# A change to a kernel

A Trainium2 kernel in Tile. Each change is traced through the code before it is run; then its result is given, and at the end why.

## The inputs

From the reference program:

~~~python
D_MODEL = 1024
BATCH = 1
SEQ = 512
DEPTH = 1
MIX_W = D_MODEL
ATT_HEADS = 8
QK_NOPE = 64
QK_ROPE = 32
V_HEAD = 64
ATT_W = ATT_HEADS * V_HEAD
Q_RANK = D_MODEL // 2
KV_RANK = D_MODEL // 4
ROPE_THETA = 10000.0
Q_BLOCK = 128
CONV_CH = MIX_W - ATT_W
CONV_GROUPS = 8
CONV_K = 31
IN_W = Q_RANK + KV_RANK + QK_ROPE + 2 * CONV_CH
PEER_HEADS = 8
PEER_NKEYS = 128
PEER_EXPERTS = PEER_NKEYS * PEER_NKEYS
PEER_TOPK = 16
PEER_DK = 128
PEER_DK_HALF = PEER_DK // 2
PEER_BLOCK = 128
PLE_DIM = 256
EPS = 1e-6
kernel_name = "hymba_mla_conformer_peer_layer"
_drawn_inputs = setup_inputs
def setup_inputs(seed: int = 0) -> dict:
    key = jax.random.key(seed)
    ks = jax.random.split(key, 32)
    f = jnp.float32
    def nrm(k, shape, scale):
        return jax.random.normal(k, shape, f) * scale
    def gain(k, shape):
        return 1.0 + 0.02 * jax.random.normal(k, shape, f)
    L = DEPTH
    x = jax.random.normal(ks[0], (BATCH, SEQ, D_MODEL), f)
    p = jax.random.normal(ks[1], (DEPTH, BATCH, SEQ, PLE_DIM), f)
    offs = jax.random.randint(ks[2], (BATCH, 1), 0, 1024, dtype=jnp.int32)
    positions = offs + jnp.arange(SEQ, dtype=jnp.int32)[None, :]
    return {
        "x": x,
        "p": p,
        "positions": positions,
        "attn_norm": gain(ks[3], (L, D_MODEL)),
        "w_in": nrm(ks[4], (L, D_MODEL, IN_W), D_MODEL ** -0.5),
        "q_norm": gain(ks[5], (L, Q_RANK)),
        "w_uq": nrm(ks[6], (L, Q_RANK, ATT_HEADS * (QK_NOPE + QK_ROPE)), Q_RANK ** -0.5),
        "kv_norm": gain(ks[7], (L, KV_RANK)),
        "w_ukv": nrm(ks[8], (L, KV_RANK, ATT_HEADS * (QK_NOPE + V_HEAD)), KV_RANK ** -0.5),
        "conv_w": nrm(ks[9], (L, CONV_K, CONV_CH), CONV_K ** -0.5),
        "conv_b": nrm(ks[10], (L, CONV_CH), 0.02),
        "conv_ln_g": gain(ks[11], (L, CONV_CH)),
        "conv_ln_b": nrm(ks[12], (L, CONV_CH), 0.02),
        "attn_out_norm": gain(ks[13], (L, ATT_W)),
        "conv_out_norm": gain(ks[14], (L, CONV_CH)),
        "w_out": nrm(ks[15], (L, MIX_W, D_MODEL), MIX_W ** -0.5),
        "ffn_norm": gain(ks[16], (L, D_MODEL)),
        "peer_wq": nrm(ks[17], (L, D_MODEL, PEER_HEADS * PEER_DK), D_MODEL ** -0.5),
        "peer_keys": nrm(ks[18], (L, PEER_HEADS, 2, PEER_NKEYS, PEER_DK_HALF), PEER_DK_HALF ** -0.5),
        "peer_u": nrm(ks[19], (L, PEER_EXPERTS, D_MODEL), D_MODEL ** -0.5),
        "peer_v": nrm(ks[20], (L, PEER_EXPERTS, D_MODEL), (PEER_HEADS ** -0.5)),
        "pl_norm": gain(ks[21], (L, D_MODEL)),
        "pl_gate_w": nrm(ks[22], (L, D_MODEL, D_MODEL), D_MODEL ** -0.5),
        "pl_gate_b": nrm(ks[23], (L, D_MODEL), 0.02),
        "pl_proj": nrm(ks[24], (L, PLE_DIM, D_MODEL), PLE_DIM ** -0.5),
        "final_norm": gain(ks[25], (D_MODEL,)),
    }
def setup_inputs(seed=0):
    import zlib
    import numpy as np
    out = dict(_drawn_inputs(seed))
    spreads = {}
    factors = {'q_norm': 3.568,
     'kv_norm': 2.769,
     'conv_ln_g': 8.748,
     'conv_ln_b': 9.706,
     'attn_out_norm': 11.121,
     'conv_out_norm': 11.647,
     'ffn_norm': 10.704,
     'pl_norm': 64.0,
     'pl_gate_b': 64.0,
     'final_norm': 7.875}
    for name, (base, spread) in spreads.items():
        noise = np.random.default_rng([zlib.crc32(name.encode()), seed]).standard_normal(out[name].shape)
        drawn = base * np.exp(spread * noise) if base else spread * noise
        out[name] = __import__('jax').numpy.asarray(drawn.astype(out[name].dtype))
    for name, factor in factors.items():
        out[name] = (out[name] * factor).astype(out[name].dtype)
    return out
~~~

## The kernel

This version passes the check below. Parts that the changes do not touch are left out, as marked.

~~~python
import math
from contextlib import ExitStack
import concourse.bass as bass
import concourse.tile as tile
from concourse import mybir
from concourse.masks import make_identity
from concourse._compat import with_exitstack
F32 = mybir.dt.float32
F32R = mybir.dt.float32r
BF16 = mybir.dt.bfloat16
F16 = mybir.dt.float16
I32 = mybir.dt.int32
# ... lines 13 to 16 left out
PSUM = bass.MemoryType.PSUM
DRAM = bass.MemoryType.DRAM
P = 128
T = 512
NT = T // P
D = 1024
KD = D // P
QR = 512
KVR = 256
RP = 32
CC = 512
INW = QR + KVR + RP + 2 * CC
NH = 8
DN = 64
DV = 64
DQ = DN + RP
CK = 31
NK = 128
TOPK = 16
NSL = NH * TOPK
PLE = 256
EPS = 1e-6
NCAND = 80
TD = 3 * P
TCH = 16
NTC = TD // TCH
GCH = 8
RING = 17
AHEAD = 2
RBUF = 3
WBUF = 4
EARLY = 66
SPILL = EARLY - 15
GSC = 32768.0
OCH = 8
OG_ACT = 2
GBUF = 4
# ... lines 54 to 61 stand in the diff
         0.10000000149011612, 0.05623413249850273, 0.03162277489900589,
         0.017782794311642647, 0.009999999776482582, 0.005623413249850273,
         0.003162277629598975, 0.0017782794311642647, 0.0010000000474974513,
         0.000562341301701963, 0.0003162277571391314, 0.00017782794020604342]
TWO_PI = [6.28125, 0.00193023681640625, 5.066394805908203e-06, 3.968374517882012e-09]
INV_2PI = 0.15915493667125702
HALF_PI = 1.5707963705062866
MAGIC = 12582912.0
PI_LIM = 3.1415925
PV = {"attn_norm": (0, 8), "q_norm": (8, 4), "kv_norm": (12, 2), "conv_w": (14, 124),
      "conv_b": (138, 4), "mix_norm": (142, 8), "ffn_norm": (150, 8), "pl_norm": (158, 8)}
NPV = 166
@with_exitstack
def hymba_layer(ctx, tc, x, xT, p_t, pos, pvec, conv_ln_g, conv_ln_b, w_in, w_uq, w_ukv, w_out,
                ffn_norm, peer_wq, keys_t, u_tab, u_t, v_tab, gate_w, gate_b, proj_w, final_norm, out):
    nc = tc.nc
    const = ctx.enter_context(tc.tile_pool(name="const", bufs=1))
    stat = ctx.enter_context(tc.tile_pool(name="stat", bufs=4))
    identf = const.tile([P, P], F32, name="identf")
    make_identity(nc, identf)
    identb = const.tile([P, P], BF16, name="identb")
    nc.vector.tensor_copy(identb, identf)
    maskb = const.tile([P, P], BF16, name="maskb")
    nc.gpsimd.memset(maskb, 0.0)
    nc.gpsimd.affine_select(out=maskb, in_=maskb, pattern=[[-1, P]], compare_op=ALU.is_ge,
                            fill=-1e30, base=0, channel_multiplier=1)
    mhalf = const.tile([P, 1], F32, name="mhalf")
    nc.vector.memset(mhalf, -0.5)
    pv = const.tile([P, NPV], F32, name="pv")
    nc.sync.dma_start(pv, pvec)
    pos_i = const.tile([P, NT], I32, name="pos_i")
    nc.sync.dma_start(pos_i, pos)
    def gain(name, k):
        o, n = PV[name]
        return pv[:, o + k:o + k + 1]
    def rsqrt_mean(ss, n, name):
        v = stat.tile([P, 1], F32, name=name + "_v", tag="rs_v")
        nc.vector.tensor_scalar(v, ss, 1.0 / n, EPS, op0=ALU.mult, op1=ALU.add)
        r = stat.tile([P, 1], F32, name=name + "_r", tag=name)
        nc.gpsimd.tensor_tensor(r, v, mhalf, op=ALU.pow)
        return r
    def sumsq(src, width, junk_pool, name):
        ss = stat.tile([P, 1], F32, name=name, tag="ss")
        junk = junk_pool.tile([P, D], BF16, name="junk", tag="junk", bufs=1)
        nc.scalar.activation(junk[:, :width], src, AF.Square, accum_out=ss)
        return ss
    def split_hi(hi, src, g=None):
        if g is None:
            nc.scalar.activation(hi, src, AF.Copy)
        else:
            nc.scalar.activation(hi, src, AF.Copy, scale=g)
    def split_lo(lo, src, hi, g=None):
        nc.vector.scalar_tensor_tensor(lo, src, 1.0 if g is None else g, hi.bitcast(F32),
                                       op0=ALU.mult, op1=ALU.subtract)
    def split(hi, lo, src, g=None):
        split_hi(hi, src, g)
        split_lo(lo, src, hi, g)
    def mm3(ps, lh, ll, rh, rl, first, last):
        nc.tensor.matmul(ps, lh, rh, start=first, stop=False)
        nc.tensor.matmul(ps, lh, rl, start=False, stop=False)
        nc.tensor.matmul(ps, ll, rh, start=False, stop=last)
    mixp = ctx.enter_context(tc.tile_pool(name="mixp", bufs=1))
    wst = ctx.enter_context(tc.tile_pool(name="wst", bufs=RBUF))
    def rows(w, k, c0, c1):
        return w[k * P:(k + 2) * P, c0:c1].rearrange("(i p) n -> p i n", p=P)
    def wpair(srcs, n, gains):
        r = wst.tile([P, 2, 512], F32, name="wr2", tag="wr")
        hi = wst.tile([P, 2, 512], F32R, name="wh2", tag="wh", bufs=WBUF)
        lo = wst.tile([P, 2, 512], F32R, name="wl2", tag="wl", bufs=WBUF)
        o = 0
        for src in srcs:
            w = src.shape[-1]
            nc.sync.dma_start(r[:, :, o:o + w], src)
            o += w
        if gains is None:
            split(hi[:, :, :n], lo[:, :, :n], r[:, :, :n])
        else:
# ... lines 139 to 146 stand in the diff
            return psp.tile([P, 512], F32, name="bank", tag="bank")
        def bank4():
# ... lines 149 to 268 stand in the diff
            else:
                s = tmp.tile([P, NH, RP], F32, name="rsrc", tag="rsrc")
                s = s[:, :heads]
                nc.vector.tensor_scalar(s, src, scale, None, op0=ALU.mult)
            cb = cos_t[:, t:t + 1, :].to_broadcast([P, heads, 16])
            sb = sin_t[:, t:t + 1, :].to_broadcast([P, heads, 16])
            m = tmp.tile([P, NH, 16], F32, name="rm", tag="rm")
            m = m[:, :heads]
            m2 = tmp.tile([P, NH, 16], F32, name="rm2", tag="rm2")
            m2 = m2[:, :heads]
            x1, x2 = s[:, :, 0:16], s[:, :, 16:32]
            nc.vector.tensor_tensor(dst[:, :, 0:16], x1, cb, op=ALU.mult)
            nc.vector.tensor_tensor(m, x2, sb, op=ALU.mult)
            nc.vector.tensor_tensor(dst[:, :, 16:32], x2, cb, op=ALU.mult)
            nc.vector.tensor_tensor(m2, x1, sb, op=ALU.mult)
            nc.vector.tensor_tensor(dst[:, :, 0:16], dst[:, :, 0:16], m, op=ALU.subtract)
            nc.vector.tensor_tensor(dst[:, :, 16:32], dst[:, :, 16:32], m2, op=ALU.add)
        def tr_heads(src, h0, dst, t):
            pt = bank4()
            for j in range(4):
                nc.tensor.transpose(pt[:DQ, j], src[:, j], identf)
            nc.scalar.activation(dst[:DQ, h0:h0 + 4, t * P:(t + 1) * P], pt[:DQ], AF.Copy)
        kT = mid.tile([P, NH, T], F32, name="kT", tag="xh")
        vhl = mid.tile([P, NT, NH, 2, DV], F32R, name="vhl")
# ... lines 293 to 324 stand in the diff
            for c in range(4):
                nc.tensor.transpose(pt[:, c], src[:, c * P:(c + 1) * P], identf)
            split(hi[:, :, t * P:(t + 1) * P], lo[:, :, t * P:(t + 1) * P], pt)
        lng = mid.tile([P, CC], F32, name="lng")
        lnb = mid.tile([P, CC], F32, name="lnb")
        nc.sync.dma_start(lng, conv_ln_g.partition_broadcast(P))
        nc.sync.dma_start(lnb, conv_ln_b.partition_broadcast(P))
        def conv_branch(t):
            ct = bank4()
            for c in range(4):
                nc.tensor.transpose(ct[:, c], cacc[:, c, t * P:(t + 1) * P], identf)
            cf = ct.rearrange("p a b -> p (a b)")
            bs = stat.tile([P, 6], F32, name="bs", tag="bs")
            nc.vector.bn_stats(bs, cf)
            ba = stat.tile([P, 2], F32, name="ba", tag="ba")
# ... lines 340 to 350 stand in the diff
            rc = rsqrt_mean(sumsq(cn, CC, tmp, "ssc"), 4 * CC, "rc")
# ... lines 352 to 358 stand in the diff
            sp = bank()
            nc.tensor.matmul(sp[:, :nk], qT[:DQ, h, t * P:(t + 1) * P], kT[:DQ, h, :nk], start=True, stop=False)
            nc.tensor.matmul(sp[:, t * P:nk], identb, maskb, start=False, stop=True)
            mx = stat.tile([P, 1], F32, name="mx", tag="mx")
            nc.vector.tensor_reduce(mx, sp[:, :nk], axis=AX.X, op=ALU.max)
            nc.vector.tensor_scalar(mx, mx, -scale, None, op0=ALU.mult)
            pr = tmp.tile([P, 512], F32, name="prob", tag="f512", bufs=4)
            sm = stat.tile([P, 1], F32, name="sm", tag="sm")
            nc.scalar.activation(pr[:, :nk], sp[:, :nk], AF.Exp, bias=mx, scale=scale, accum_out=sm)
            rs = stat.tile([P, 1], F32, name="rs", tag="rs", bufs=6)
            nc.vector.reciprocal(rs, sm)
            return pr, rs
        def att_transpose(t, h, pr):
            pt = bank4()
            for j in range(t + 1):
                nc.tensor.transpose(pt[:, j], pr[:, j * P:(j + 1) * P], identf)
            ph = tmp.tile([P, 4, P], F32R, name="ph", tag="ph", bufs=3)
            pl = tmp.tile([P, 4, P], F32R, name="pl", tag="pl", bufs=3)
# ... lines 377 to 384 stand in the diff
                nc.tensor.matmul(av.rearrange("p a d -> p (a d)"), ph[:, j],
                                 vhl[:, j, h].rearrange("p a d -> p (a d)"), start=j == 0, stop=False)
                nc.tensor.matmul(av[:, 0], pl[:, j], vhl[:, j, h, 0], start=False, stop=j == t)
            nc.scalar.activation(att[:, h], av[:, 0], AF.Copy, scale=rs)
            nc.vector.scalar_tensor_tensor(att[:, h], av[:, 1], rs, att[:, h], op0=ALU.mult, op1=ALU.add)
            if h == NH - 1:
# ... lines 391 to 423 stand in the diff
    xnl = mixp.tile([P, KD, T], F32R, name="xnl", tag="mixl")
    dense = ExitStack()
    ps_a = dense.enter_context(tc.tile_pool(name="ps_a", bufs=2, space=PSUM))
    s8 = ExitStack()
    s8p = s8.enter_context(tc.tile_pool(name="s8p", bufs=4, side="right"))
    sc = [s8p.tile([P, 2 * NH, NK], F32, name=f"sc{t}", tag="s8") for t in range(NT)]
    with ExitStack() as fs:
        ps_mm = fs.enter_context(tc.tile_pool(name="ps_mm", bufs=4, space=PSUM))
        ps_tr = fs.enter_context(tc.tile_pool(name="ps_tr", bufs=2, space=PSUM))
        tmp = fs.enter_context(tc.tile_pool(name="tmp", bufs=2))
        mid = fs.enter_context(tc.tile_pool(name="mid", bufs=1))
        h1 = [acc0] + [mid.tile([P, D], F32, name=f"h1_{t}") for t in range(1, NT)]
        for t in range(NT):
            nc.sync.dma_start(h1[t], x[t * P:(t + 1) * P, :])
        for n in range(2):
            cs = slice(n * 512, (n + 1) * 512)
            ps = [ps_mm.tile([P, 512], F32, name="ops", tag="mm") for _ in range(NT)]
            for k2 in range(0, KD, 2):
                hi, lo = wpair([rows(w_out, k2, n * 512, n * 512 + 512)], 512,
                               [gain("mix_norm", k) for k in (k2, k2 + 1)])
                for i in range(2):
                    k = k2 + i
                    for t in range(NT):
                        mm3(ps[t], mixh[:, k, t * P:(t + 1) * P], mixl[:, k, t * P:(t + 1) * P], hi[:, i], lo[:, i],
# ... lines 448 to 471 stand in the diff
            if t:
                nc.sync.dma_start(hd[t], h1[t])
            rf = rsqrt_mean(sumsq(h1[t], D, tmp, "ssf"), D, "rf")
            xt = tmp.tile([P, D], F32, name="xt", tag="xt") if t else xn0
            nc.vector.scalar_tensor_tensor(xt, h1[t], rf, fng, op0=ALU.mult, op1=ALU.mult)
            for g in range(2):
                pt = ps_tr.tile([P, 4, P], F32, name="ttr", tag="tr")
                for c in range(4):
                    nc.tensor.transpose(pt[:, c], xt[:, (g * 4 + c) * P:(g * 4 + c + 1) * P], identf)
                split(xnh[:, g * 4:g * 4 + 4, t * P:(t + 1) * P], xnl[:, g * 4:g * 4 + 4, t * P:(t + 1) * P], pt)
        for g in range(2):
            kraw = mid.tile([P, 4, 2 * NK], F32, name="kraw", tag="kraw")
            nc.vector.memset(kraw, 0.0)
            nc.sync.dma_start(kraw[0:64, :, 0:NK], keys_t[0][:, g * 4:g * 4 + 4])
            nc.sync.dma_start(kraw[64:128, :, NK:], keys_t[1][:, g * 4:g * 4 + 4])
            kbh = mid.tile([P, 4, 2 * NK], F32R, name="kbh", tag="kbh")
            kbl = mid.tile([P, 4, 2 * NK], F32R, name="kbl", tag="kbl")
            split(kbh, kbl, kraw)
            qTh = mid.tile([P, 4, T], F32R, name="pqh", tag="pqh")
            qTl = mid.tile([P, 4, T], F32R, name="pql", tag="pql")
            ps = [ps_mm.tile([P, 512], F32, name="qps", tag="mm") for _ in range(4)]
            for k2 in range(0, KD, 2):
                hi, lo = wpair([rows(peer_wq, k2, g * 512, g * 512 + 512)], 512, None)
                for i in range(2):
                    k = k2 + i
                    for j in range(4):
                        mm3(ps[j], hi[:, i, j * P:(j + 1) * P], lo[:, i, j * P:(j + 1) * P], xnh[:, k], xnl[:, k],
                            k == 0, k == KD - 1)
            for j in range(4):
                split(qTh[:, j], qTl[:, j], ps[j])
            for t in (1, 2, 3, 0):
                for j in range(0, 4, 2):
                    h = g * 4 + j
                    ps = ps_mm.tile([P, 512], F32, name="sps", tag="mm")
                    for i in range(2):
                        mm3(ps[:, i * 256:(i + 1) * 256], qTh[:, j + i, t * P:(t + 1) * P],
                            qTl[:, j + i, t * P:(t + 1) * P], kbh[:, j + i], kbl[:, j + i], True, True)
                    nc.scalar.activation(sc[t][:, 2 * h:2 * h + 4].rearrange("p a n -> p (a n)"), ps, AF.Copy)
    acts = {}
    actp = dense.enter_context(tc.tile_pool(name="actp", bufs=RING))
    ready = {}
    def stage(key, src, shape):
        r = wst.tile(shape, F32, name="tr", tag="wr")
        nc.sync.dma_start(r, src)
        hi = wst.tile(shape, F32R, name="th", tag="wh", bufs=WBUF)
        lo = wst.tile(shape, F32R, name="tl", tag="wl", bufs=WBUF)
# ... lines 518 to 522 left out
    def dense_act(e):
        hi, lo = ready.pop(("A", e))
        ps = ps_a.tile([P, TD], F32, name="aps", tag="a")
# ... lines 526 to 533 left out
    gat = dense.enter_context(tc.tile_pool(name="gat", bufs=GBUF))
    gact = gat.tile([P, NSL], F32, name="gact", bufs=1)
    def gathered():
        for s in range(NSL):
# ... lines 538 to 540 left out
            junk = gat.tile([P, D], BF16, name="gj", tag="gj", bufs=1)
# ... lines 542 to 554 left out
    with ExitStack() as fs:
        ps_g = fs.enter_context(tc.tile_pool(name="ps_g", bufs=4, space=PSUM))
        ps_tr = fs.enter_context(tc.tile_pool(name="ps_tr", bufs=2, space=PSUM))
        tmp = fs.enter_context(tc.tile_pool(name="tmp", bufs=1))
        ohp = fs.enter_context(tc.tile_pool(name="ohp", bufs=2))
        mid = fs.enter_context(tc.tile_pool(name="mid", bufs=1))
# ... lines 561 to 563 left out
        def topk(t):
# ... lines 565 to 640 left out
            pt = ps_tr.tile([P, 4, P], F32, name="str", tag="tr")
# ... lines 642 to 653 left out
            for c in range(P // TCH):
                stg = s8p.tile([P, NK, TCH], F32, name="stg", tag="s8")
                for c0 in range(0, TCH, OCH):
                    cs = slice(c * TCH + c0, c * TCH + c0 + OCH)
# ... lines 658 to 665 left out
                    for q in range(OG_ACT):
                        nc.scalar.activation(og[:, 0, :, q], o2[:, :, q], AF.Copy,
                                             scale=gs[:, cs.start + q:cs.start + q + 1])
# ... lines 669 to 671 left out
                    for q in range(0, OCH, 4):
# ... lines 673 to 676 left out
                        nc.scalar.activation(stg[:, :, c0 + q:c0 + q + 4].rearrange("p n t -> p t n"), gp, AF.Copy,
                                             scale=1.0 / GSC)
# ... lines 679 to 697 left out
        for _ in rt:
            pass
    s8.close()
    with ExitStack() as fs:
# ... lines 702 to 726 left out
        def dense_out(e, first, last):
            hi, lo = ready.pop(("V", e))
            ch, cl = ready.pop(("C", e))
            for b in range(3):
                bs = slice(b * P, (b + 1) * P)
                for n in range(2):
                    cs = slice(n * 512, (n + 1) * 512)
# ... lines 734 to 745 left out
        units = []
# ... lines 747 to 751 left out
        def prep(u):
            kind, i = u
# ... lines 754 to 761 left out
        for j, (kind, i) in enumerate(units):
# ... lines 763 to 770 left out
        for _ in gu:
# ... lines 772 to 779 left out
        def head(t, pool, tag):
# ... lines 781 to 783 left out
            for g in range(2):
                pt = pool.tile([P, 512], F32, name="hst", tag=tag).rearrange("p (a b) -> p a b", a=4)
# ... lines 786 to 791 left out
        def gate_mm(ps, t, k, w):
            hi, lo = w[k // 2]
# ... lines 794 to 803 left out
        for b in range(3):
            for n in range(2):
                cs = slice(n * 512, (n + 1) * 512)
                nc.vector.tensor_tensor(hrow[b + 1][:, cs], vps[b][n], hrow[b + 1][:, cs], op=ALU.add)
        vst.close()
        with ExitStack() as ts:
            ps_t = ts.enter_context(tc.tile_pool(name="ps_t", bufs=6, space=PSUM))
# ... lines 811 to 817 left out
            def finish(t, n, ps):
                cs = slice(n * 512, (n + 1) * 512)
# ... lines 820 to 841 left out
            for t in range(1, NT):
                pl = ps_t.tile([P, 512], F32, name="gpl", tag="t")
# ... lines 844 to 847 left out
def kernel(x, p, positions, attn_norm, w_in, q_norm, w_uq, kv_norm, w_ukv, conv_w, conv_b, conv_ln_g,
# ... lines 849 to 875 left out
    for name, v in ins.items():
        a = A(v)
        arrays["in_" + name] = a
        args.append(nc.dram_tensor("in_" + name, a.shape, mybir.dt.from_np(a.dtype), kind="ExternalInput").ap())
    args.append(nc.dram_tensor("out_y", (T, D), F32, kind="ExternalOutput").ap())
# ... lines 881 to 884 left out
~~~

## The check

Each version is built for the chip and then run in the instruction-level simulator with its race detector on. The run must end, and the outputs must be finite and agree with the reference within bounds. A version can fail by a data race, a semaphore race, a deadlock, NaN or inf, wrong values, a read of memory that it has not written, or a refusal by the build. The simulator fills memory that was never written with NaN and refuses most reads of bytes that still belong to an earlier tile. Tile gives a tile its slot at its first write; tiles of one tag take their slots in the order in which the code first writes them, while other ready work may be reordered; a deadlock over slots is found when the kernel is built.

## Change 1, to the kernel above

~~~diff
--- before.py
+++ after.py
@@ -54,8 +54,12 @@
 G_EARLY = 40
 G_FROM = 20
 N_ROUTE = 231
-CONV_PE = (3,)
-LN_AT = 6
+CONV_PE = (1,)
+TAPS = (9, 7, 7, 0)
+FILL = (2.5, 2.0, 1.5, 1.0)
+LAG_T = 2
+LAG_V = 3
+LN_AT = 20
 W_PAIR = 4.3
 W_SOLO = 1.9
 FREQS = [1.0, 0.5623413324356079, 0.3162277638912201, 0.17782793939113617,
@@ -139,8 +143,11 @@
             for i in range(2):
                 split(hi[:, i, :n], lo[:, i, :n], r[:, i, :n], gains[i])
         return hi, lo
+    dram = ctx.enter_context(tc.tile_pool(name="dram", bufs=1, space=DRAM))
+    ppd = dram.tile([NT, P, D], F32, name="ppd")
     with ExitStack() as fs:
-        psp = fs.enter_context(tc.tile_pool(name="psp", bufs=8, space=PSUM))
+        psp = fs.enter_context(tc.tile_pool(name="psp", bufs=7, space=PSUM))
+        psc = fs.enter_context(tc.tile_pool(name="psc", bufs=1, space=PSUM))
         tmp = fs.enter_context(tc.tile_pool(name="tmp", bufs=2))
         mid = fs.enter_context(tc.tile_pool(name="mid", bufs=1))
         def bank():
@@ -149,120 +156,142 @@
             return bank().rearrange("p (a b) -> p a b", a=4)
         xh = mid.tile([P, KD, T], F32R, name="xh", tag="xh")
         xl = mid.tile([P, KD, T], F32R, name="xl", tag="xl")
+        rx = []
         def load_x(k):
             r = wst.tile([P, 2, 512], F32, name="xraw", tag="wr")
             nc.sync.dma_start(r, rows(xT, k, 0, T))
             for i in range(2):
                 split(xh[:, k + i], xl[:, k + i], r[:, i])
-        rx = []
-        def x_stats():
-            for t in range(NT):
-                xr = tmp.tile([P, D], F32, name="xr", tag="xr", bufs=1)
-                nc.sync.dma_start(xr, x[t * P:(t + 1) * P, :])
-                rx.append(rsqrt_mean(sumsq(xr, D, tmp, f"ssx{t}"), D, f"rx{t}"))
-        def project(w, kn, spans, gname, ah, al, consume, before=None):
+        def x_stats(t):
+            xr = wst.tile([P, D], F32, name="xr", tag="wr")
+            nc.sync.dma_start(xr, x[t * P:(t + 1) * P, :])
+            rx.append(rsqrt_mean(sumsq(xr, D, tmp, f"ssx{t}"), D, f"rx{t}"))
+        waiting = []
+        def flush():
+            while waiting:
+                waiting.pop(0)()
+        def project(w, spans, gname, consume, before=None, after=None):
             n = sum(b - a for a, b in spans)
             ps = [bank() for _ in range(NT)]
-            for k2 in range(0, kn, 2):
+            for k2 in range(0, KD, 2):
                 if before:
                     before(k2)
                 hi, lo = wpair([rows(w, k2, a, b) for a, b in spans], n, [gain(gname, k2), gain(gname, k2 + 1)])
                 for i in range(2):
                     k = k2 + i
                     for t in range(NT):
-                        mm3(ps[t][:, :n], ah[:, k, t * P:(t + 1) * P], al[:, k, t * P:(t + 1) * P],
-                            hi[:, i, :n], lo[:, i, :n], k == 0, k == kn - 1)
-            if before:
-                x_stats()
+                        mm3(ps[t][:, :n], xh[:, k, t * P:(t + 1) * P], xl[:, k, t * P:(t + 1) * P],
+                            hi[:, i, :n], lo[:, i, :n], k == 0, k == KD - 1)
+                flush()
+                if after:
+                    after(k2)
             for t in range(NT):
-                consume(t, ps[t][:, :n])
+                waiting.append(consume(t, ps[t][:, :n]))
+        sin_t = mid.tile([P, NT, 16], F32, name="sin_t")
+        cos_t = mid.tile([P, NT, 16], F32, name="cos_t")
+        def rotary_tables():
+            pos_f = mid.tile([P, NT], F32, name="pos_f")
+            nc.vector.tensor_copy(pos_f, pos_i)
+            ang = mid.tile([P, NT, 16], F32, name="ang")
+            for i in range(16):
+                nc.vector.tensor_scalar(ang[:, :, i], pos_f, FREQS[i], None, op0=ALU.mult)
+            for dst, shift in ((sin_t, 0.0), (cos_t, 0.25)):
+                kt = mid.tile([P, NT, 16], F32, name="kt")
+                nc.vector.tensor_scalar(kt, ang, INV_2PI, shift, op0=ALU.mult, op1=ALU.add)
+                nc.vector.tensor_scalar(kt, kt, MAGIC, None, op0=ALU.add)
+                nc.vector.tensor_scalar(kt, kt, MAGIC, None, op0=ALU.subtract)
+                red = mid.tile([P, NT, 16], F32, name="red")
+                src = ang
+                for c in TWO_PI:
+                    nc.vector.scalar_tensor_tensor(red, kt, -c, src, op0=ALU.mult, op1=ALU.add)
+                    src = red
+                if shift:
+                    nc.vector.tensor_scalar(red, red, HALF_PI, None, op0=ALU.add)
+                nc.vector.tensor_scalar(red, red, PI_LIM, -PI_LIM, op0=ALU.min, op1=ALU.max)
+                nc.scalar.activation(dst, red, AF.Sin)
         yT = mid.tile([P, 4, CK - 1 + T], F32, name="yT")
         nc.vector.memset(yT[:, :, :CK - 1], 0.0)
         def use_glu(half):
             def use(t, ps):
-                y = tmp.tile([P, 256], F32, name="y", tag="y")
+                y = tmp.tile([P, 256], F32, name="y", tag="y", bufs=4)
                 nc.scalar.activation(y, ps[:, 256:], AF.Sigmoid, scale=rx[t])
                 nc.vector.scalar_tensor_tensor(y, ps[:, :256], rx[t], y, op0=ALU.mult, op1=ALU.mult)
-                pt = bank4()
-                for c in range(2):
-                    nc.tensor.transpose(pt[:, c], y[:, c * P:(c + 1) * P], identf)
-                nc.scalar.activation(yT[:, 2 * half:2 * half + 2, CK - 1 + t * P:CK - 1 + (t + 1) * P],
-                                     pt[:, :2], AF.Copy)
+                def turn():
+                    pt = bank4()
+                    for c in range(2):
+                        nc.tensor.transpose(pt[:, c], y[:, c * P:(c + 1) * P], identf)
+                    nc.scalar.activation(yT[:, 2 * half:2 * half + 2, CK - 1 + t * P:CK - 1 + (t + 1) * P],
+                                         pt[:, :2], AF.Copy)
+                return turn
             return use
-        A0 = QR + KVR + RP
-        for half in (1, 0):
-            c0 = half * 256
-            project(w_in, KD, [(A0 + c0, A0 + c0 + 256), (A0 + CC + c0, A0 + CC + c0 + 256)], "attn_norm",
-                    xh, xl, use_glu(half), before=load_x if half else None)
-        sin_t = mid.tile([P, NT, 16], F32, name="sin_t")
-        cos_t = mid.tile([P, NT, 16], F32, name="cos_t")
-        pos_f = mid.tile([P, NT], F32, name="pos_f")
-        nc.vector.tensor_copy(pos_f, pos_i)
-        ang = mid.tile([P, NT, 16], F32, name="ang")
-        for i in range(16):
-            nc.vector.tensor_scalar(ang[:, :, i], pos_f, FREQS[i], None, op0=ALU.mult)
-        for dst, shift in ((sin_t, 0.0), (cos_t, 0.25)):
-            kt = mid.tile([P, NT, 16], F32, name="kt")
-            nc.vector.tensor_scalar(kt, ang, INV_2PI, shift, op0=ALU.mult, op1=ALU.add)
-            nc.vector.tensor_scalar(kt, kt, MAGIC, None, op0=ALU.add)
-            nc.vector.tensor_scalar(kt, kt, MAGIC, None, op0=ALU.subtract)
-            red = mid.tile([P, NT, 16], F32, name="red")
-            src = ang
-            for c in TWO_PI:
-                nc.vector.scalar_tensor_tensor(red, kt, -c, src, op0=ALU.mult, op1=ALU.add)
-                src = red
-            if shift:
-                nc.vector.tensor_scalar(red, red, HALF_PI, None, op0=ALU.add)
-            nc.vector.tensor_scalar(red, red, PI_LIM, -PI_LIM, op0=ALU.min, op1=ALU.max)
-            nc.scalar.activation(dst, red, AF.Sin)
+        cacc = mid.tile([P, 4, T], F32, name="cacc")
+        def tap(c, j):
+            o = PV["conv_w"][0] + c * CK + j
+            return pv[:, o:o + 1]
+        def conv_dve():
+            for pair in ((2, 3), (0, 1)):
+                for j in range(CK):
+                    for c in pair:
+                        if c in CONV_PE:
+                            continue
+                        if j == 0:
+                            nc.vector.tensor_scalar(cacc[:, c], yT[:, c, 0:T], tap(c, 0), gain("conv_b", c),
+                                                    op0=ALU.mult, op1=ALU.add)
+                        else:
+                            nc.vector.scalar_tensor_tensor(cacc[:, c], yT[:, c, j:j + T], tap(c, j), cacc[:, c],
+                                                           op0=ALU.mult, op1=ALU.add)
+                        yield
+        def conv_pe():
+            for c in CONV_PE:
+                yh = mid.tile([P, CK - 1 + T], F32R, name="yh", tag="yh")
+                yl = mid.tile([P, CK - 1 + T], F32R, name="yl", tag="yl")
+                split(yh, yl, yT[:, c])
+                ps = psc.tile([P, T], F32, name="cps", tag="cps")
+                for j in range(CK):
+                    dh = tmp.tile([P, P], F32R, name="dh", tag="dh", bufs=3)
+                    dl = tmp.tile([P, P], F32R, name="dl", tag="dl", bufs=3)
+                    split(dh, dl, identf, tap(c, j))
+                    mm3(ps, dh, dl, yh[:, j:j + T], yl[:, j:j + T], j == 0, j == CK - 1)
+                    yield 0.64
+                nc.scalar.activation(cacc[:, c], ps, AF.Identity, bias=gain("conv_b", c))
+        conv = conv_dve()
+        def taps(n):
+            for _ in range(n):
+                next(conv, None)
         kpe = mid.tile([P, NT, RP], F32, name="kpe")
         rq, rkv = {}, {}
         lath = mixp.tile([P, KD, T], F32R, name="lath", tag="mixh")
         latl = mixp.tile([P, KD, T], F32R, name="latl", tag="mixl")
         def use_kv(t, ps):
-            kvf = tmp.tile([P, KVR], F32, name="kvf", tag="y")
+            kvf = tmp.tile([P, KVR], F32, name="kvf", tag="y", bufs=4)
             nc.scalar.activation(kvf, ps[:, :KVR], AF.Copy, scale=rx[t])
             nc.vector.tensor_scalar(kpe[:, t], ps[:, KVR:], rx[t], None, op0=ALU.mult)
-            rkv[t] = rsqrt_mean(sumsq(kvf, KVR, tmp, "sskv"), KVR, f"rkv{t}")
-            pt = bank4()
-            for c in range(2):
-                nc.tensor.transpose(pt[:, c], kvf[:, c * P:(c + 1) * P], identf)
-            split(lath[:, 4:6, t * P:(t + 1) * P], latl[:, 4:6, t * P:(t + 1) * P], pt[:, :2])
+            def turn():
+                rkv[t] = rsqrt_mean(sumsq(kvf, KVR, tmp, "sskv"), KVR, f"rkv{t}")
+                pt = bank4()
+                for c in range(2):
+                    nc.tensor.transpose(pt[:, c], kvf[:, c * P:(c + 1) * P], identf)
+                split(lath[:, 4:6, t * P:(t + 1) * P], latl[:, 4:6, t * P:(t + 1) * P], pt[:, :2])
+            return turn
         def use_q(t, ps):
             qf = tmp.tile([P, QR], F32, name="qf", tag="f512", bufs=4)
             nc.scalar.activation(qf, ps, AF.Copy, scale=rx[t])
-            rq[t] = rsqrt_mean(sumsq(qf, QR, tmp, "ssq"), QR, f"rq{t}")
-            pt = bank4()
-            for c in range(4):
-                nc.tensor.transpose(pt[:, c], qf[:, c * P:(c + 1) * P], identf)
-            split(lath[:, 0:4, t * P:(t + 1) * P], latl[:, 0:4, t * P:(t + 1) * P], pt)
-        project(w_in, KD, [(QR, QR + KVR + RP)], "attn_norm", xh, xl, use_kv)
-        project(w_in, KD, [(0, QR)], "attn_norm", xh, xl, use_q)
-        cacc = mid.tile([P, 4, T], F32, name="cacc")
-        def tap(c, j):
-            o = PV["conv_w"][0] + c * CK + j
-            return pv[:, o:o + 1]
-        for c in CONV_PE:
-            yh = mid.tile([P, CK - 1 + T], F32R, name="yh", tag="yh")
-            yl = mid.tile([P, CK - 1 + T], F32R, name="yl", tag="yl")
-            split(yh, yl, yT[:, c])
-            ps = bank()
-            for j in range(CK):
-                dh = tmp.tile([P, P], F32R, name="dh", tag="dh", bufs=3)
-                dl = tmp.tile([P, P], F32R, name="dl", tag="dl", bufs=3)
-                split(dh, dl, identf, tap(c, j))
-                mm3(ps, dh, dl, yh[:, j:j + T], yl[:, j:j + T], j == 0, j == CK - 1)
-            nc.scalar.activation(cacc[:, c], ps, AF.Identity, bias=gain("conv_b", c))
-        for j in range(CK):
-            for c in range(4):
-                if c in CONV_PE:
-                    continue
-                if j == 0:
-                    nc.vector.tensor_scalar(cacc[:, c], yT[:, c, 0:T], tap(c, 0), gain("conv_b", c),
-                                            op0=ALU.mult, op1=ALU.add)
-                else:
-                    nc.vector.scalar_tensor_tensor(cacc[:, c], yT[:, c, j:j + T], tap(c, j), cacc[:, c],
-                                                   op0=ALU.mult, op1=ALU.add)
+            def turn():
+                rq[t] = rsqrt_mean(sumsq(qf, QR, tmp, "ssq"), QR, f"rq{t}")
+                pt = bank4()
+                for c in range(4):
+                    nc.tensor.transpose(pt[:, c], qf[:, c * P:(c + 1) * P], identf)
+                split(lath[:, 0:4, t * P:(t + 1) * P], latl[:, 0:4, t * P:(t + 1) * P], pt)
+            return turn
+        A0 = QR + KVR + RP
+        def glu_spans(half):
+            c0 = A0 + half * 256
+            return [(c0, c0 + 256), (c0 + CC, c0 + CC + 256)]
+        project(w_in, glu_spans(1), "attn_norm", use_glu(1), before=load_x, after=lambda k: x_stats(k // 2))
+        rotary_tables()
+        project(w_in, glu_spans(0), "attn_norm", use_glu(0), after=lambda k: taps(TAPS[0]))
+        project(w_in, [(QR, QR + KVR + RP)], "attn_norm", use_kv, after=lambda k: taps(TAPS[1]))
+        project(w_in, [(0, QR)], "attn_norm", use_q, after=lambda k: taps(TAPS[2]))
         def rotate(dst, src, scale, t, heads):
             if scale is None:
                 s = src
@@ -293,32 +322,41 @@
         kro = mid.tile([P, NT, RP], F32, name="kro")
         for t in range(NT):
             rotate(kro[:, t:t + 1], kpe[:, t:t + 1], None, t, 1)
-        def use_ukv(c):
-            def use(t, ps):
-                kf = tmp.tile([P, 4, DQ], F32, name="kf", tag="kf")
-                nc.vector.tensor_copy(kf[:, :, DN:], kro[:, t:t + 1].to_broadcast([P, 4, RP]))
-                pr = ps.rearrange("p (h d) -> p h d", h=4)
-                nc.scalar.activation(kf[:, :, :DN], pr[:, :, :DN], AF.Copy, scale=rkv[t])
-                vh = vhl[:, t, c * 4:c * 4 + 4, 0]
-                nc.scalar.activation(vh, pr[:, :, DN:], AF.Copy, scale=rkv[t])
-                nc.vector.scalar_tensor_tensor(vhl[:, t, c * 4:c * 4 + 4, 1], pr[:, :, DN:], rkv[t],
-                                               vh.bitcast(F32), op0=ALU.mult, op1=ALU.subtract)
-                tr_heads(kf, c * 4, kT, t)
-            return use
         qT = mid.tile([P, NH, T], F32, name="qT", tag="xl")
-        def use_uq(c):
-            def use(t, ps):
-                qs = tmp.tile([P, 4, DQ], F32, name="qs", tag="kf")
-                pr = ps.rearrange("p (h d) -> p h d", h=4)
-                nc.scalar.activation(qs[:, :, :DN], pr[:, :, :DN], AF.Copy, scale=rq[t])
-                rotate(qs[:, :, DN:], pr[:, :, DN:], rq[t], t, 4)
-                tr_heads(qs, c * 4, qT, t)
-            return use
-        for c in range(2):
-            project(w_ukv, 2, [(c * 512, c * 512 + 512)], "kv_norm", lath[:, 4:6], latl[:, 4:6], use_ukv(c))
-            project(w_uq, 4, [(c * 384, c * 384 + 384)], "q_norm", lath, latl, use_uq(c))
-        mixh = mixp.tile([P, KD, T], F32R, name="mixh", tag="mixh")
-        mixl = mixp.tile([P, KD, T], F32R, name="mixl", tag="mixl")
+        def use_ukv(c, t, ps):
+            kf = tmp.tile([P, 4, DQ], F32, name="kf", tag="kf")
+            nc.vector.tensor_copy(kf[:, :, DN:], kro[:, t:t + 1].to_broadcast([P, 4, RP]))
+            pr = ps.rearrange("p (h d) -> p h d", h=4)
+            nc.scalar.activation(kf[:, :, :DN], pr[:, :, :DN], AF.Copy, scale=rkv[t])
+            vh = vhl[:, t, c * 4:c * 4 + 4, 0]
+            nc.scalar.activation(vh, pr[:, :, DN:], AF.Copy, scale=rkv[t])
+            nc.vector.scalar_tensor_tensor(vhl[:, t, c * 4:c * 4 + 4, 1], pr[:, :, DN:], rkv[t],
+                                           vh.bitcast(F32), op0=ALU.mult, op1=ALU.subtract)
+            return lambda: tr_heads(kf, c * 4, kT, t)
+        def use_uq(c, t, ps):
+            qs = tmp.tile([P, 4, DQ], F32, name="qs", tag="kf")
+            pr = ps.rearrange("p (h d) -> p h d", h=4)
+            nc.scalar.activation(qs[:, :, :DN], pr[:, :, :DN], AF.Copy, scale=rq[t])
+            rotate(qs[:, :, DN:], pr[:, :, DN:], rq[t], t, 4)
+            return lambda: tr_heads(qs, c * 4, qT, t)
+        made = set()
+        def units(c):
+            for kind, w, kn, n, gname, ko, use in (("kv", w_ukv, 2, 512, "kv_norm", 4, use_ukv),
+                                                   ("q", w_uq, 4, 384, "q_norm", 0, use_uq)):
+                ws = [wpair([rows(w, k, c * n, c * n + n)], n, [gain(gname, k), gain(gname, k + 1)])
+                      for k in range(0, kn, 2)]
+                for t in range(NT):
+                    ps = bank()[:, :n]
+                    for k in range(kn):
+                        hi, lo = ws[k // 2]
+                        mm3(ps, lath[:, ko + k, t * P:(t + 1) * P], latl[:, ko + k, t * P:(t + 1) * P],
+                            hi[:, k % 2, :n], lo[:, k % 2, :n], k == 0, k == kn - 1)
+                    turn = use(c, t, ps)
+                    flush()
+                    waiting.extend((turn, lambda key=(kind, c, t): made.add(key)))
+                    if t == NT - 1 and kind == "q":
+                        flush()
+                    yield kn * n * 3 / 2400
         scale = DQ ** -0.5
         def tr_split(src, hi, lo, t):
             pt = bank4()
@@ -340,11 +378,11 @@
             nc.vector.bn_aggr(ba, bs)
             rl = rsqrt_mean(ba[:, 1:2], 1, "rl")
             yield
-            cn = tmp.tile([P, CC], F32, name="cn", tag="cn")
+            cn = tmp.tile([P, CC], F32, name="cn", tag="cn", bufs=3)
             nc.vector.tensor_scalar(cn, cf, ba[:, 0:1], rl, op0=ALU.subtract, op1=ALU.mult)
             nc.vector.tensor_tensor(cn, cn, lng, op=ALU.mult)
             nc.vector.tensor_tensor(cn, cn, lnb, op=ALU.add)
-            th = tmp.tile([P, CC], F32, name="th", tag="th", bufs=1)
+            th = tmp.tile([P, CC], F32, name="th", tag="junk", bufs=1)
             nc.scalar.activation(th, cn, AF.Tanh, scale=0.5)
             yield
             nc.vector.scalar_tensor_tensor(cn, th, 1.0, cn, op0=ALU.add, op1=ALU.mult)
@@ -352,7 +390,7 @@
             yield
             nc.vector.tensor_scalar(cn, cn, rc, 0.5, op0=ALU.mult, op1=ALU.mult)
             yield
-            tr_split(cn, mixh[:, 4:8], mixl[:, 4:8], t)
+            yield cn
         atts = {}
         def att_scores(t, h):
             nk = (t + 1) * P
@@ -377,8 +415,8 @@
             split(ph[:, :t + 1], pl[:, :t + 1], pt[:, :t + 1])
             return ph, pl
         def att_values(t, h, ph, pl, rs):
-            if h == 0:
-                atts[t] = tmp.tile([P, NH, DV], F32, name="att", tag="att")
+            if t not in atts:
+                atts[t] = tmp.tile([P, NH, DV], F32, name="att", tag="att", bufs=4)
             att = atts[t]
             av = bank()[:, :2 * DV].rearrange("p (a d) -> p a d", a=2)
             for j in range(t + 1):
@@ -391,33 +429,78 @@
                 af = att.rearrange("p h d -> p (h d)")
                 ra = rsqrt_mean(sumsq(af, CC, tmp, "ssa"), CC, "ra")
                 nc.vector.tensor_scalar(af, af, ra, None, op0=ALU.mult)
-        items = [(t, h) for t in range(NT) for h in range(NH)]
+        def embedding():
+            pth, ptl = wpair([rows(p_t, 0, 0, T)], T, None)
+            for n in range(2):
+                hi, lo = wpair([rows(proj_w, 0, n * 512, n * 512 + 512)], 512, None)
+                for t in range(NT):
+                    ps = bank()
+                    for k in range(2):
+                        mm3(ps, pth[:, k, t * P:(t + 1) * P], ptl[:, k, t * P:(t + 1) * P], hi[:, k], lo[:, k],
+                            k == 0, k == 1)
+                    po = tmp.tile([P, 512], F32, name="po", tag="cn", bufs=3)
+                    nc.scalar.activation(po, ps, AF.Copy)
+                    nc.sync.dma_start(ppd[t, :, n * 512:n * 512 + 512], po)
+                    yield 1.28
+        def filler():
+            yield from units(0)
+            yield from units(1)
+            yield from conv_pe()
+            made.add("conv")
+            yield from embedding()
+        fill = filler()
+        items = [(t, h) for c in range(2) for t in range(NT) for h in range(c * 4, c * 4 + 4)]
         n_it = len(items)
         soft, tran = {}, {}
-        branch = [g for g in map(conv_branch, range(NT))]
+        branch = [(t, conv_branch(t)) for t in range(NT)]
+        credit = 0.0
+        def norm_step():
+            if not branch:
+                return False
+            cn = next(branch[0][1])
+            if cn is not None:
+                tr_split(cn, mixh[:, 4:8], mixl[:, 4:8], branch.pop(0)[0])
+            return True
         for s in range(n_it + 7):
             if s < n_it:
-                soft[s] = att_scores(*items[s])
-            if 0 <= s - 2 < n_it:
-                tran[s - 2] = att_transpose(*items[s - 2], soft[s - 2][0])
-            if 0 <= s - 3 < n_it:
-                i = s - 3
+                t, h = items[s]
+                while ("q", h // 4, t) not in made:
+                    next(fill)
+                soft[s] = att_scores(t, h)
+            if 0 <= s - LAG_T < n_it:
+                tran[s - LAG_T] = att_transpose(*items[s - LAG_T], soft[s - LAG_T][0])
+            credit += FILL[items[s][0]] if s < n_it else 0.0
+            while credit > 0:
+                w = next(fill, None)
+                if w is None:
+                    break
+                credit -= w
+            taps(TAPS[3])
+            if 0 <= s - LAG_V < n_it:
+                i = s - LAG_V
                 att_values(*items[i], *tran.pop(i), soft.pop(i)[1])
+            if s == LN_AT:
+                while "conv" not in made:
+                    next(fill)
+                for _ in conv:
+                    pass
+                mixh = mixp.tile([P, KD, T], F32R, name="mixh", tag="mixh")
+                mixl = mixp.tile([P, KD, T], F32R, name="mixl", tag="mixl")
             if s >= LN_AT:
-                i = (s - LN_AT) // 5
-                if i < NT:
-                    next(branch[i], None)
-            if 0 <= s - 6 < n_it and items[s - 6][1] == NH - 1:
-                t = items[s - 6][0]
+                norm_step()
+            if 0 <= s - LAG_V - 3 < n_it and items[s - LAG_V - 3][1] == NH - 1:
+                t = items[s - LAG_V - 3][0]
                 tr_split(atts.pop(t).rearrange("p h d -> p (h d)"), mixh[:, 0:4], mixl[:, 0:4], t)
+        for _ in fill:
+            pass
+        while norm_step():
+            pass
     hpool = ctx.enter_context(tc.tile_pool(name="hpool", bufs=1))
-    dram = ctx.enter_context(tc.tile_pool(name="dram", bufs=1, space=DRAM))
     acc0 = hpool.tile([P, D], F32, name="acc0")
     xn0 = hpool.tile([P, D], F32, name="xn0")
     hd = dram.tile([NT, P, D], F32, name="hd")
     gd = dram.tile([NTC, P, NK, TCH], F32, name="gd")
     ad = dram.tile([SPILL, P, TD], F32, name="ad")
-    ppd = dram.tile([NT, P, D], F32, name="ppd")
     pidx = hpool.tile([P, NSL], I32, name="pidx")
     pg0 = hpool.tile([P, NSL], F32, name="pg0")
     xnh = mixp.tile([P, KD, T], F32R, name="xnh", tag="mixh")
@@ -448,24 +531,6 @@
                             k == 0, k == KD - 1)
             for t in range(NT):
                 nc.vector.tensor_tensor(h1[t][:, cs], ps[t], h1[t][:, cs], op=ALU.add)
-        ph = mid.tile([P, 2, T], F32R, name="pTh", tag="pqh")
-        pl = mid.tile([P, 2, T], F32R, name="pTl", tag="pql")
-        pr = mid.tile([P, 2, T], F32, name="pTr", tag="kraw")
-        for k in range(2):
-            nc.sync.dma_start(pr[:, k], p_t[k * P:(k + 1) * P, :])
-        split(ph, pl, pr)
-        for n in range(2):
-            cs = slice(n * 512, (n + 1) * 512)
-            ps = [ps_mm.tile([P, 512], F32, name="pps", tag="mm") for _ in range(NT)]
-            hi, lo = wpair([rows(proj_w, 0, n * 512, n * 512 + 512)], 512, None)
-            for k in range(2):
-                for t in range(NT):
-                    mm3(ps[t], ph[:, k, t * P:(t + 1) * P], pl[:, k, t * P:(t + 1) * P], hi[:, k], lo[:, k],
-                        k == 0, k == 1)
-            for t in range(NT):
-                po = tmp.tile([P, 512], F32, name="po", tag="po")
-                nc.scalar.activation(po, ps[t], AF.Copy)
-                nc.sync.dma_start(ppd[t, :, cs], po)
         fng = mid.tile([P, D], F32, name="fng")
         nc.sync.dma_start(fng, ffn_norm.partition_broadcast(P))
         for t in range(NT):
~~~

### Trace

1. Hunks in order.
 - Constants: `CONV_PE=(1,)`, `TAPS`, `FILL`, `LAG_T=2`, `LAG_V=3`, `LN_AT=20`.
 - `dram` and `ppd` move ahead of the front block. `psp` goes from 8 to 7 banks, and `psc` takes 1.
 - Front half: `xr` moves to tag "wr". `project` defers transposes through `waiting`/`flush`. `conv_dve` and `conv_pe` become generators. "y" gets 4 slots.
 - Heads: `use_ukv`/`use_uq` become `units(c)`, with the `made` set.
 - `conv_branch`: "cn" gets 3 slots, `th` moves to tag "junk" (1 slot), and a last `yield cn` is added.
 - Attention: "att" gets 4 slots. Items run head half first. `embedding` (tag "cn", wst pairs) acts as filler. `mixh`/`mixl` are made at s=20.
 - Later phase: the old embedding block goes.

2. PSUM: 7+1 = 8 banks of [P,512] F32, exactly the 16 KiB per partition. `cps` accumulates over 31 taps with yields between them. Can another group clear its bits? It has its own bank in `psc`, and `start` is true only at j=0. The Trainium skill's PSUM page limits that clearing to the one bank written, so interleaved groups cannot reach it.

3. `project` for `glu_spans(1)`: `before=load_x` fills xh/xl pairs k2=0,2,4,6 ahead of their matmuls. `after` calls `x_stats(0..3)`, so `rx` holds four entries before the first `consume`. `xr` is 4096 bytes, as is a "wr" slot.

4. Deferred turns: four y tiles wait, and "y" has 4 slots. The next project flushes them at k2=0, before its own consumes claim "y". The PSUM need is four project banks plus turn banks that are read at once, within 7. The four `qf` turns (f512, 4 slots) flush in the first kv unit, before any `prob`. That unit reads lath[:,4:6] and `rkv`, whose turns were flushed in the q projection. `rq` and lath[:,0:4] are set by the flush before the first q unit.

5. Do the taps read yT before it is written? Pair (2,3) needs 62 yields.
 - Project 0 runs 4x9=36 of them, each after `flush()`, and the k2=0 flush holds the half-1 turns that write chunks 2 and 3.
 - The kv project brings the count to 64. Numbers 63 and 64 read chunk 0, whose half-0 turns were flushed at that project's k2=0.
 - The q project brings it to 92. Chunk 1 is skipped without a yield, so the total is 62+31=93. `for _ in conv: pass` at s=20 runs the last.
 - Chunk 1 comes from `conv_pe`, forced by `while "conv" not in made`.
 So all of `cacc` is written before `conv_branch` first transposes it.

6. Units: at s=0 the loop wants ("q",0,0). It runs kv t=0..3, then q t=0; q t=1's flush performs q0's turn and adds its key. The last kv turn is flushed by q t=0. At q t=3 the extra `flush()` adds its key before the yield, so the loop cannot meet an exhausted generator. Scores for heads 0-3 then find kT, qT and vhl written, and c=1 repeats this.
 Tag "kf" has 2 slots. Unit u+1 writes its own while u's waits, then u's is flushed, so two are live and u+2 finds one free. In "wh"/"wl", kv takes one pair and q two, out of 4.

7. kT and qT take the slots of xh and xl. All readers of those are in the four projects, earlier in code. lath's matmul reads are only in `units`, and `made` holding "conv" means both units ended, so `mixh` at s=20 follows every one of them. The first mixh write is the `tr_split` at s=24, and the first attention one is i=19 at s=25.

8. Attention pipeline: `prob` is made at s and transposed at s+2, so 3 are live out of 4. ph/pl are used one trip later (3 slots). `rs` is used at s+3 (6 slots). Items with c=0 open att for t=0..3, none popped until s=25, so 4 are live out of 4. Each receives heads 0-3, then 4-7, before its norm at h=7. i=31 has values at s=34 and its split at s=37; the loop ends at s=38.

9. Slot cycle on "junk"? At s=21 `norm_step` writes `th`. At s=22 `att_values` for i=19 (t=0, h=7) runs first and claims `junk` in `sumsq`, while th's reader `scalar_tensor_tensor(cn, th, 1.0, cn...)` comes later in code. The Square therefore waits for that DVE instruction. What does the DVE instruction need? Only `th` and `cn`, both already written; it claims no tile and needs nothing from `ra`. It is ready work that can be placed ahead of the blocked Square and the `rs_v` step behind it. th is released and the wait ends. The remaining h=7 points are s=26 (before th of t=1), 30 and 34, and none falls between a th and its reader. Only a strictly code-ordered scheduler would stall here.

10. `ct` is held over one yield while other banks are claimed. Those are each read at once, so the other six keep turning over. "cn" holds at most one norm tile, because only `branch[0]` advances; the other two slots pass between `po` tiles, freed by their DMA. No wait leads back to `ct`'s reader.

11. `norm_step`: yields follow `rl`, `th`, `rc`, the scaling, then `cn`, so five calls per t and no StopIteration. s=20..38 gives 19 calls; `while norm_step()` gives the twentieth and then returns False. All of mixh[:,4:8] is written before w_out. The later `units = []` rebinds a name after `for _ in fill` has drained the generator.

12. SBUF, in bytes per partition.
 - const 1760; mixp 32768; wst 11x4096=45056.
 - mid: xh, xl, vhl 49152; yT 8672; tables 1312; cacc 8192; kpe/kro 1024; yh/yl 4352; lng/lnb 4096; total 76800.
 - tmp: junk 2048, y 4096, f512 8192, dh/dl 3072, kf 3072, rotate tiles 4096, cn 6144, ph/pl 12288, att 8192; total 51200.
 - stat: about 94 printed slots of 32 bytes, near 3.0 KiB; a few tail tags may be unseen.
 The sum is about 210.6 thousand against about 208 KiB. It fits by about 2 KiB. Growth over the earlier version is 2048: xr -4096, th -2048, y +2048, cn +2048, att +4096.

13. `embedding`: `rows(p_t,0,0,T)` loads both 128-row blocks into a [P,2,512] slot, as the removed code did in two DMAs. ACT empties PSUM to `po`, and a sync-queue DMA writes `ppd`, all eight pieces, before the block ends. The later reader of `ppd` is left out, but the tile is the same name and shape and is tracked.

14. Weighing: every new read has an earlier writer in code, and no slot wait closes a cycle. The riskiest access is `junk` claimed over a live `th` at s=22, closed by `nc.vector.scalar_tensor_tensor(cn, th, 1.0, cn, ...)`, which depends on nothing behind it. The narrow SBUF margin is second. A pass is the forecast; if that is wrong, a build-time slot deadlock on "junk" is likeliest.

Verdict before the run: it passes the check (chance of passing: 80 in 100).

### Result

The version passed the check.

## Why change 1 passed

A near version read memory that it had not written, or went out of bounds:

~~~text
RuntimeError: Attempt to read data for sbuf tensor qT_999 (id: 142) accessed memory that's potentially conflicting with
  - xl_101 (line 158, id: 13)
~~~

From that version to this one (the hunks that bear on the fault; 5 others are left out):

~~~diff
--- before.py
+++ after.py
@@ -354,11 +354,8 @@
                     turn = use(c, t, ps)
                     flush()
-                    waiting.append(turn)
+                    waiting.extend((turn, lambda key=(kind, c, t): made.add(key)))
                     if t == NT - 1 and kind == "q":
                         flush()
-                    made.add((kind, c, t))
                     yield kn * n * 3 / 2400
-        mixh = mixp.tile([P, KD, T], F32R, name="mixh", tag="mixh")
-        mixl = mixp.tile([P, KD, T], F32R, name="mixl", tag="mixl")
         scale = DQ ** -0.5
         def tr_split(src, hi, lo, t):
~~~

The easiest break was the deferred `tr_heads` turn. In `units`, the transpose that writes `qT` is queued and runs only at a later `flush()`, while the attention loop asks `while ("q", h // 4, t) not in made`. The line that keeps this right is `waiting.extend((turn, lambda key=(kind, c, t): made.add(key)))`: the key enters `made` only after its turn has been traced, so `att_scores(0, 0)` comes after the write of `qT` for t=0.

The near version had `waiting.append(turn)` and, before the yield, `made.add((kind, c, t))`. At s=0 the q unit for t=0 queued its turn and declared itself done. The loop stopped, and `att_scores` read `qT` before any `tr_heads` for it. `qT` shares tag "xl" with `xl` and takes its slot at its first write, so the read reached bytes still held by `xl`. That fits the message, a read of `qT_999` conflicting with `xl_101`; it does not name the instruction, but `att_scores` is the only reader of `qT` in the printed code, and s=0 is its first call.

The deciding rule, from the checker's description, is that most reads of bytes that still belong to an earlier tile are refused, this one among them.

On a chip. No chip run of this version is shown, and a pass in the simulator leaves that open.

The trace in hindsight. The forecast was right. Step 6 decided it: `q t=1's flush performs q0's turn and adds its key` names the order that the near version lacked: there the same flush performed q0's turn, but the key had been added before it. The last step ranked the `junk` slot above it as the riskiest access, but the near version's run shows the key order to be the live one. Recounts agree: 92 taps before the loop out of 93, 19 norm calls and a twentieth, and about 2 KiB spare. Step 9 rested on an inference about scheduling. Step 12 allowed for unseen tail tags, and step 13 on a left-out reader of `ppd`. The pass settles the slot order, the space and that reader for this build and simulator run.

To carry over. When a producer's last write is deferred into a queue, check that the flag its consumer waits on is set after the queued write is traced, not when it is queued; do so first where the written tile reuses another tile's tag.
